# A change to a kernel

A Trainium2 kernel in raw Bass. Each change is traced through the code before it is run; then its result is given, and at the end why.

## The inputs

From the reference program:

~~~python
D_MODEL = 1024
BATCH = 1
SEQ = 256
DEPTH = 2
DEC_BATCH = 8
DEC_SEQ = 8
PAST_LEN = 2048
PAGE_SIZE = 128
MIX_WIDTH = D_MODEL
SGU_HEADS = 4
SGU_WIDTH = MIX_WIDTH // 2
SGU_HEAD_DIM = SGU_WIDTH // SGU_HEADS
CHUNK = 128
POOL_WINDOWS = (2, 4, 8, 16)
POOL_GROUPS = len(POOL_WINDOWS)
POOL_WIDTH = MIX_WIDTH - SGU_WIDTH
POOL_GROUP_DIM = POOL_WIDTH // POOL_GROUPS
POOL_BUF = max(POOL_WINDOWS) - 1
IN_WIDTH = 2 * SGU_WIDTH + POOL_WIDTH
D_FF = 7 * D_MODEL // 2
N_EXPERTS = 8
TOP_K = 2
N_DENSE = (DEPTH + 1) // 2
N_MOE = DEPTH // 2
EPS = 1e-6
kernel_name = 'hybrid_sgu_pool_adaln_decoder_step'
_drawn_inputs = setup_inputs
def setup_inputs(seed: int = 0) -> dict:
    key = jax.random.key(seed)
    ks = jax.random.split(key, 32)
    f32 = jnp.float32
    nrm = lambda k, shape, s: jax.random.normal(k, shape, f32) * s
    gain = lambda k, shape: 1.0 + nrm(k, shape, 0.02)
    return {
        'x_prompt': nrm(ks[0], (BATCH, SEQ, D_MODEL), 1.0),
        'x_sample': nrm(ks[1], (DEC_BATCH, DEC_SEQ, D_MODEL), 1.0),
        'state_pool': nrm(ks[2], (DEPTH, DEC_BATCH, POOL_BUF, POOL_WIDTH), 1.0),
        'c_prompt': nrm(ks[3], (BATCH, D_MODEL), 1.0),
        'c_sample': nrm(ks[4], (DEC_BATCH, D_MODEL), 1.0),
        'norm1_g': gain(ks[5], (DEPTH, D_MODEL)),
        'norm2_g': gain(ks[6], (DEPTH, D_MODEL)),
        'ada_w': nrm(ks[7], (DEPTH, D_MODEL, 6 * D_MODEL), 0.5 * D_MODEL ** -0.5),
        'ada_b': nrm(ks[8], (DEPTH, 6 * D_MODEL), 0.02),
        'w_in': nrm(ks[9], (DEPTH, D_MODEL, IN_WIDTH), D_MODEL ** -0.5),
        'v_norm_g': gain(ks[10], (DEPTH, SGU_WIDTH)),
        'v_norm_b': nrm(ks[11], (DEPTH, SGU_WIDTH), 0.02),
        'sgu_w': nrm(ks[12], (DEPTH, SGU_HEADS, CHUNK, CHUNK), CHUNK ** -0.5),
        'sgu_b': 1.0 + nrm(ks[13], (DEPTH, SGU_HEADS, CHUNK), 0.1),
        'pool_w': nrm(ks[14], (DEPTH, POOL_GROUPS, POOL_GROUP_DIM, POOL_GROUP_DIM), POOL_GROUP_DIM ** -0.5),
        'pool_scale': 1.0 + nrm(ks[15], (DEPTH, POOL_WIDTH), 0.1),
        'branch_a_g': gain(ks[16], (DEPTH, SGU_WIDTH)),
        'branch_b_g': gain(ks[17], (DEPTH, POOL_WIDTH)),
        'w_out': nrm(ks[18], (DEPTH, MIX_WIDTH, D_MODEL), MIX_WIDTH ** -0.5),
        'ffn_w1': nrm(ks[19], (N_DENSE, D_MODEL, D_FF), D_MODEL ** -0.5),
        'ffn_w3': nrm(ks[20], (N_DENSE, D_MODEL, D_FF), D_MODEL ** -0.5),
        'ffn_w2': nrm(ks[21], (N_DENSE, D_FF, D_MODEL), D_FF ** -0.5),
        'router_w': nrm(ks[22], (N_MOE, D_MODEL, N_EXPERTS), D_MODEL ** -0.5),
        'moe_w1': nrm(ks[23], (N_MOE, N_EXPERTS, D_MODEL, D_FF), D_MODEL ** -0.5),
        'moe_w3': nrm(ks[24], (N_MOE, N_EXPERTS, D_MODEL, D_FF), D_MODEL ** -0.5),
        'moe_w2': nrm(ks[25], (N_MOE, N_EXPERTS, D_FF, D_MODEL), D_FF ** -0.5),
        'final_g': gain(ks[26], (D_MODEL,)),
    }
def setup_inputs(seed=0):
    import zlib
    import numpy as np
    out = dict(_drawn_inputs(seed))
    spreads = {}
    factors = {'norm2_g': 3.449,
     'v_norm_g': 2.907,
     'v_norm_b': 2.82,
     'branch_a_g': 6.145,
     'branch_b_g': 6.316,
     'final_g': 2.777}
    for name, (base, spread) in spreads.items():
        noise = np.random.default_rng([zlib.crc32(name.encode()), seed]).standard_normal(out[name].shape)
        drawn = base * np.exp(spread * noise) if base else spread * noise
        out[name] = __import__('jax').numpy.asarray(drawn.astype(out[name].dtype))
    for name, factor in factors.items():
        out[name] = (out[name] * factor).astype(out[name].dtype)
    return out
~~~

## The kernel

This version passes the check below. Parts that the changes do not touch are left out, as marked.

~~~python
from contextlib import ExitStack
import numpy as np
import concourse.bass as bass
import concourse.mybir as mybir
F32 = mybir.dt.float32
F32R = mybir.dt.float32r
I32 = mybir.dt.int32
U32 = mybir.dt.uint32
ALU = mybir.AluOpType
ACT = mybir.ActivationFunctionType
AX = mybir.AxisListType
P = 128
D = 1024
KD = D // P
DEPTH = 2
NP_TOK = 256
NSEQ = 8
TS = 8
NS_TOK = NSEQ * TS
T = NP_TOK + NS_TOK
# ... lines 21 to 23 left out
ROWS = 1 + NSEQ
NMOD = 6 * KD
QROWS = 32
H = 4
# ... lines 28 to 32 left out
B = 512
KB = B // P
# ... lines 35 to 37 left out
NV = 84
R_N1, R_N2, R_ADAB, R_PS, R_AG, R_BG, R_FG = 0, 8, 16, 64, 68, 72, 76
RAW = 6
SPL = 3
EXTRA_MAX = 4
NI = E + EXTRA_MAX
AHEAD = 2
# ... lines 45 to 66 stand in the diff
for part in PARTS:
    if part[0] == "ada":
        for _ in range(part[1]):
# ... lines 70 to 77 left out
U_OF_PLAIN = [u for u, (plain, _) in enumerate(KIND) if plain]
U_OF_SPLIT = [u for u, (plain, _) in enumerate(KIND) if not plain]
U_MOE, S_MOE = len(KIND), n_split
# ... lines 81 to 87 stand in the diff
        'c_prompt': (1, D), 'c_sample': (NSEQ, D), 'norm1_g': (DEPTH, D), 'norm2_g': (DEPTH, D),
        'ada_w': (DEPTH, D, 6 * D), 'ada_b': (DEPTH, 6 * D), 'w_in': (DEPTH, D, 3 * HALF),
        'v_norm_g': (DEPTH, HALF), 'v_norm_b': (DEPTH, HALF), 'sgu_w': (DEPTH, H, P, P), 'sgu_b': (DEPTH, H, P),
        'pool_w': (DEPTH, H, P, P), 'pool_scale': (DEPTH, HALF), 'branch_a_g': (DEPTH, HALF),
        'branch_b_g': (DEPTH, HALF), 'w_out': (DEPTH, D, D), 'ffn_w1': (1, D, DFF), 'ffn_w3': (1, D, DFF),
        'ffn_w2': (1, DFF, D), 'router_w': (1, D, E), 'moe_w1': (1, E, D, DFF), 'moe_w3': (1, E, D, DFF),
        'moe_w2': (1, E, DFF, D), 'final_g': (D,),
    }
    out_shapes = [(1, NP_TOK, D), (NSEQ, TS, D), (DEPTH, 1, BUF, HALF), (DEPTH, NSEQ, BUF, HALF),
                  (DEPTH, 1, P, HALF), (DEPTH, NSEQ, TS, HALF)]
    d = {n: nc.dram_tensor(f"in_{n}", s, F32, kind="ExternalInput").ap() for n, s in shapes.items()}
    d['tok_rows'] = nc.dram_tensor("tok_rows", (T, D), F32, kind="Internal").ap()
    d['slot_rows'] = nc.dram_tensor("slot_rows", (P, NBLK), F32, kind="Internal").ap()
    d['mod_rows'] = nc.dram_tensor("mod_rows", (3, KD * ROWS, P), F32, kind="Internal").ap()
    d['item_rows'] = nc.dram_tensor("item_rows", (NI * P, D), F32, kind="Internal").ap()
# ... lines 103 to 105 left out
def write_program(nc, ctx, d, o):
    def sb(name, shape, dt=F32):
        return ctx.enter_context(nc.sbuf_tensor(name, shape, dt))
    def sem(name):
        return ctx.enter_context(nc.semaphore(name))
    vec = sb("vec", [P, DEPTH, NV])
# ... lines 112 to 114 left out
    raw = sb("raw", [P, RAW, KB, B])
# ... lines 116 to 143 left out
    sq = hf
# ... lines 145 to 147 left out
    mod = sb("mod", [P, DEPTH, NMOD, ROWS])
# ... lines 149 to 152 left out
    ones = sb("ones", [P, P])
# ... lines 154 to 228 left out
    mod_cols = [gain[:, 1, 1].rearrange("p k r -> p (k r)"),
                mod[:, 1, 3 * KD:4 * KD].rearrange("p k r -> p (k r)"),
                mod[:, 1, 5 * KD:6 * KD].rearrange("p k r -> p (k r)")]
    xrow = x[:].rearrange("p a b -> p (a b)")
    y0 = [htok[:, b, :] for b in range(NBLK)]
    y1 = [hrow[:, 0:D], hrow[:, D:2 * D], xrow[:, 0:D]]
    diag = hrow[:, 2 * D:2 * D + NBLK * P].rearrange("p (b t) -> p b t", t=P)
# ... lines 236 to 239 left out
    ps = ctx.enter_context(nc.psum_tensor("ps", [P, 8, 512], F32))
    raw_in = [sem(f"raw_in{i}") for i in range(RAW)]
    hi_ready = sem("hi_ready")
    lo_ready = sem("lo_ready")
# ... lines 244 to 256 left out
    half_in = [sem(f"half_in{i}") for i in range(RAW)]
# ... lines 258 to 265 left out
    mod_add = sem("mod_add")
    x_cp = sem("x_cp")
    x_new = sem("x_new")
# ... lines 269 to 274 stand in the diff
    sampled = sem("sampled")
    affine = sem("affine")
    hhi = sem("hhi")
# ... lines 278 to 378 left out
    def _(sp):
        def load(u, src, dst=None):
            if u >= RAW:
                plain, n = KIND[u - RAW]
                sp.wait_ge(plain_used if plain else lo_ready, n + 1)
            sp.dma_start(raw[:, u % RAW] if dst is None else dst, src).then_inc(raw_in[u % RAW], 16)
        def load_ada(g, i0, i1):
            l, part, _ = GROUPS[g]
            for i in range(i0, i1):
                u = U_OF_PLAIN[GROUP_AT[g] + i]
                if g <= FIRST_B:
                    half = [d['ada_w'][l][P * k:P * (k + 1), 0:GROUP_COLS].rearrange("p (c h n) -> p c h n", c=2, h=2)[:, :, g, :]
# ... lines 391 to 396 stand in the diff
        def load_in(l, j):
            r, c = IN_ORDER[l][j]
            load(U_OF_SPLIT[S_IN[l] + j], wblock(d['w_in'][l], r, 2 - c))
        def load_out(l, j):
            load(U_OF_SPLIT[S_OUT[l] + j], wblock(d['w_out'][l], *OUT_ORDER[j]))
        def load_first_mixer():
            load_ada(FIRST_A, 0, 4)
            load_in(0, 0)
            load_in(0, 1)
            load_ada(FIRST_B, 0, 4)
            load_in(0, 2)
            load_in(0, 3)
            load_ada(SELF_A[0], 0, 4)
            load_in(0, 4)
# ... lines 411 to 422 stand in the diff
            load_in(1, 1)
            load_ada(SELF_A[1], 6, 8)
            for j in range(2, N_IN):
                load_in(1, j)
                load_ada(SELF_B[1], 2 * j - 4, 2 * j - 2)
            for j in range(N_OUT):
                load_out(1, j)
        sp.dma_start(crow[0:1, :], d['c_prompt']).then_inc(c_in, 16)
        sp.dma_start(crow[1:ROWS, :], d['c_sample']).then_inc(c_in, 16)
        for b in range(2):
            sp.dma_start(xtok[:, b, :], d['x_prompt'][0, b * P:(b + 1) * P, :]).then_inc(x_in, 16)
        sp.dma_start(xtok[0:NS_TOK, 2, :], d['x_sample'].rearrange("b t d -> (b t) d")).then_inc(x_in, 16)
        load_first_mixer()
# ... lines 436 to 442 stand in the diff
            for j, src in enumerate(dyn_units(*w, s)):
                sp.wait_ge(lo_ready, s * 6 + (S_FFN + 4 - 6 + j - RAW + 1))
                slot = (U_FFN + 4 + j) % RAW
                sp.dma_start(raw[:, slot], src).then_inc(raw_in[slot], 16)
        for j, src in enumerate(step_units(*w, NSTEP)):
            load(U_FFN + 4 + 6 * (NSTEP - 1) + j, src)
        load_next_mixer()
        sp.wait_ge(rows_cp, 2)
        sp.dma_start(d['mod_rows'].rearrange("j q c -> q j c"), mrow[0:KD * ROWS]).then_inc(rows_out, 16)
        sp.wait_ge(pool_mm, H * DEPTH)
        sp.wait_ge(d_done, DEPTH)
        sp.wait_ge(rows_out, 16)
        for j, (wide, narrow) in enumerate(((scale_row, scale_s), (shift_row, shift_s), (gt2p, gt2s[0:NS_TOK]))):
            by_row = d['mod_rows'][j].rearrange("(k r) c -> r k c", r=ROWS)
            sp.dma_start(wide.rearrange("p (k c) -> p k c", c=P), by_row[0].partition_broadcast(P)).then_inc(rows_in, 16)
            for b in range(NSEQ):
                sp.dma_start(narrow[b * TS:(b + 1) * TS].rearrange("p (k c) -> p k c", c=P),
                             by_row[1 + b].partition_broadcast(TS)).then_inc(rows_in, 16)
        def load_item(i, e):
            w = (d['moe_w1'][0, e], d['moe_w3'][0, e], d['moe_w2'][0, e])
            def put(j, src, s=None):
                n = i * N_FFN + (S_MOE + j - RAW + 1)
                sp.wait_ge(lo_ready, n if s is None else n + s * 6)
                slot = (U_MOE + j) % RAW
                sp.dma_start(raw[:, slot], src).then_inc(raw_in[slot], 16)
            for j, src in enumerate(step_units(*w, 0)):
                put(j, src)
            with sp.Fori(1, NSTEP) as s:
# ... lines 471 to 474 left out
        sp.wait_ge(plain_used, n_plain)
        with sp.Fori(0, E) as e:
            load_item(e, e)
        sp.wait_ge(routed, 1)
        n_items = sp.value_load(table[0:1, EXTRA_MAX:EXTRA_MAX + 1], min_val=E, max_val=E + EXTRA_MAX)
        with sp.If(n_items > E):
            with sp.Fori(E, n_items) as i:
                ex = sp.value_load(table[0:1, bass.ds(i - E, 1)], min_val=0, max_val=E - 1)
                load_item(i, ex)
            sp.nop()
        for b in range(NBLK):
            n = BLK[b]
            sp.wait_ge(y_done, b + 1)
            dst = o[0][0, b * P:(b + 1) * P, :] if b < 2 else o[1].rearrange("b t d -> (b t) d")
            sp.dma_start(dst, y1[b][0:n]).then_inc(y_stored, 16)
        sp.wait_ge(y_stored, 16 * NBLK)
        sp.wait_ge(stored, 16 * DEPTH * 3)
        sp.wait_ge(v_stored, 16 * DEPTH * 2)
    @block.gpsimd
    def _(gp):
        steps = [0]
        def step(ins):
            steps[0] += 1
            ins.then_inc(pool_step, 1)
            gp.wait_ge(pool_step, steps[0])
# ... lines 500 to 508 left out
        step(g.affine_select(out=ident[:], in_=ident[:], compare_op=ALU.not_equal, fill=1.0, base=0,
                             pattern=[[-1, P]], channel_multiplier=1))
# ... lines 511 to 535 left out
        gp.wait_ge(plain_used, GROUP_AT[FIRST_B + 1])
# ... lines 537 to 539 left out
        for l in range(DEPTH):
# ... lines 541 to 550 left out
            if l == 0:
                for j in range(DEPTH):
                    gp.dma_start(o[3][j, :, 0:BUF - TS, :], d['state_pool'][j, :, TS:BUF, :]).then_inc(stored, 16)
                gp.wait_ge(prep_cp, 5)
                step(g.affine_select(out=gw[:], in_=gw[:], compare_op=ALU.is_ge, fill=0.0, base=0,
# ... lines 556 to 561 stand in the diff
            gp.wait_ge(st_cp, l + 1)
            gp.dma_start(o[2][l, 0], pst[NS_TOK:NS_TOK + BUF]).then_inc(stored, 16)
            gp.dma_start(o[3][l, :, BUF - TS:, :], pst[0:NS_TOK]).then_inc(stored, 16)
# ... lines 565 to 573 left out
        for k in range(0, KD, 2):
            gp.wait_ge(x_new, 2 * KD // 2 + k // 2 + 1)
            g.tensor_tensor(xs_scaled[:, k:k + 2, :].rearrange("p k (b t) -> p k b t", t=TS),
                            x[:, k:k + 2, NP_TOK:T].rearrange("p k (b t) -> p k b t", t=TS),
                            gain[:, 1, 1, k:k + 2, 1:ROWS].unsqueeze(3).to_broadcast([P, 2, NSEQ, TS]),
# ... lines 579 to 630 left out
        gp.wait_ge(lo_ready, n_items * N_FFN + (S_MOE - 4))
# ... lines 632 to 636 left out
    def _(act):
        a = nc.scalar
        cur = [0]
        def hi(s, n=None):
            u = U_OF_SPLIT[s]
            act.wait_ge(raw_in[u % RAW], 16 * (u // RAW + 1))
            if s >= SPL:
                act.wait_ge(split_used, s - SPL + 1)
            a.activation(w_hi[:, s % SPL], raw[:, u % RAW], ACT.Copy).then_inc(hi_ready, 1)
        def hi_loop(u0, s0, j, t, per):
            act.wait_ge(raw_in[(u0 + j) % RAW], t * 16 + 16 * ((u0 + j) // RAW + 1))
            act.wait_ge(split_used, per + (s0 + j - SPL + 1))
            a.activation(w_hi[:, (s0 + j) % SPL], raw[:, (u0 + j) % RAW], ACT.Copy).then_inc(hi_ready, 1)
        def hi_to(s):
            while cur[0] < s:
                hi(cur[0])
                cur[0] += 1
# ... lines 654 to 661 left out
        def ada_rows(g):
            act.wait_ge(plain_used, GROUP_AT[g + 1])
            if g >= 1:
                act.wait_ge(row_tr, g)
            a.activation(modrow[:], ps[:, ROW_BANK[g], :], ACT.Copy).then_inc(row_out, 1)
        def std(n, bank, width):
            act.wait_ge(ssum, n + 1)
            a.activation(stdt[:], ps[:, bank, 0:T], ACT.Sqrt, scale=1.0 / width, bias=eps[:]).then_inc(std_ready, 1)
        def first_std():
# ... lines 671 to 680 left out
            a.activation(v_std[0:NS_TOK, 2:3], v_mv[0:NS_TOK, 2, 0:1], ACT.Sqrt, scale=1.0 / D,
                         bias=eps[0:NS_TOK]).then_inc(std_ready, 1)
        def norm_std(l, which):
            n = 2 * l + which
            for k in range(0, KD, 2):
# ... lines 686 to 691 left out
                a.activation(sq[:, k:k + 2, :], x[:, k:k + 2, :], ACT.Square).then_inc(sq_ready, 1)
            std(4 * l + 3 * which, 0, D)
        def norm_affine(l, which):
            n = 2 * l + which
            for b in range(KD // 2):
# ... lines 697 to 699 left out
                for k in (2 * b, 2 * b + 1):
                    a.activation(hf[:, k, 0:NP_TOK], hf[:, k, 0:NP_TOK], ACT.Identity,
                                 scale=gain[:, l, which, k, 0:1],
                                 bias=mod[:, l, 3 * KD * which + k, 0:1]).then_inc(affine, 1)
# ... lines 704 to 710 left out
        def mix_hi(l, k0, n_mix):
            for k in range(0, H, 2):
                act.wait_ge(mixed, n_mix + k // 2 + 1)
                a.activation(h_hi[:, k0 + k:k0 + k + 2, 0:T], hf[:, k0 + k:k0 + k + 2, :], ACT.Copy).then_inc(mixed_hi, 1)
        def yb_copy(l, gi):
            act.wait_ge(pool_mm, H * l + gi + 1)
            a.activation(yb[:, gi, :], ps[:, POOL_BANK[gi], 0:T], ACT.Copy,
                         scale=vec[:, l, R_PS + gi:R_PS + gi + 1]).then_inc(yb_done, 1)
# ... lines 719 to 732 left out
        def pool_norm(l):
            act.wait_ge(yb_done, H * (l + 1))
            for k in range(0, H, 2):
                a.activation(uT[:, k:k + 2, :], yb[:, k:k + 2, :], ACT.Square).then_inc(sq_ready, 1)
            act.wait_ge(v_var, l + 1)
            a.activation(v_std[:], v_mv[:, :, 1], ACT.Sqrt, bias=eps[:]).then_inc(v_sd, 1)
# ... lines 739 to 772 left out
        def mixer(l):
            act.wait_ge(split_used, S_IN[l] + N_IN)
            a.activation(uT[:], ps[:, 0:H, 0:T], ACT.Gelu_apprx_tanh).then_inc(u_out, 1)
            if l:
                ada_rows(SELF_B[1])
            mix_hi(l, H, 4 * l)
            hi_to(S_OUT[l] + 2)
            if l:
                act.wait_ge(rows_tr, 1)
                a.activation(s_rows[0:ROWS], ps[0:ROWS, 6, 3 * P:3 * P + E], ACT.Copy).then_inc(rows_cp, 1)
                a.activation(mrow[0:KD * ROWS], ps[0:KD * ROWS, 6, 0:3 * P].rearrange("p (j c) -> p j c", c=P),
                             ACT.Copy).then_inc(rows_cp, 1)
            if l == 0:
                ada_rows(SELF_B[0])
            hi_to(S_OUT[l] + 3)
            act.wait_ge(ya_done, l + 1)
            for k in range(0, H, 2):
                a.activation(sq[:, k:k + 2, :], uT[:, k:k + 2, :], ACT.Square).then_inc(sq_ready, 1)
            std(4 * l + 2, 0, HALF)
            mix_hi(l, 0, 4 * l + 2)
            hi_to(S_OUT[l] + N_OUT)
            if l == 0:
                hi_to(S_FFN + 1)
# ... lines 796 to 799 left out
        ada_rows(FIRST_A)
        hi_to(S_IN[0] + 1)
        first_hi(0)
        hi_to(S_IN[0] + 3)
        ada_rows(FIRST_B)
# ... lines 805 to 811 left out
            a.activation(silu_t[:], ps[:, 0:KB, 0:T], ACT.Silu).then_inc(f_silu, 1)
        def ffn_hi(used, mul, out=g_hi):
            act.wait_ge(split_used, used)
# ... lines 815 to 820 stand in the diff
        hi_to(s0 + 6)
        ffn_hi(s0 + 4, 1)
        act.dma_start(rw[:], d['router_w'][0].rearrange("(k p) e -> p k e", p=P)).then_inc(rw_in, 16)
        u1, s1 = U_FFN + 4, S_FFN + 4
# ... lines 825 to 834 left out
        hi_to(cur[0] + 2)
        act.wait_ge(f_lo, 6)
        ffn_silu(s1 + 32)
        hi_to(cur[0] + 3)
        ffn_hi(s1 + 34, 7, h_hi)
        hi_to(cur[0] + 1)
# ... lines 841 to 853 left out
        a.activation(tok_sb[:], tok_ss[:, 0, :], ACT.Identity, scale=1.0 / D, bias=eps[:]).then_inc(tok_sq, 1)
        for b in range(NBLK):
            tok_square(b, 1)
        for b in range(NBLK):
            n = BLK[b]
            act.wait_ge(tok_sq, NBLK + 2 + b)
            a.activation(tok_sd[0:n, b:b + 1], tok_ss[0:n, 1, b:b + 1], ACT.Sqrt, scale=1.0 / D,
                         bias=tok_sb[0:n, b:b + 1]).then_inc(tok_std, 1)
# ... lines 862 to 872 left out
        for b in range(NBLK):
# ... lines 874 to 877 left out
            a.activation(x_tok[0:n, b, HALF:D], ps[0:n, 4 + b, :], ACT.Copy).then_inc(xtok_cp, 1)
# ... lines 879 to 887 left out
        def e_item(i, last):
            def e_up(j, s=None):
                k = i * N_FFN if s is None else i * N_FFN + s * 6
                turn = i * (N_FFN // RAW) if s is None else i * (N_FFN // RAW) + s
                hi_loop(U_MOE, S_MOE, j, turn, k)
            def e_silu_step(s):
                act.wait_ge(split_used, i * N_FFN + (S_MOE + 2) if s is None else i * N_FFN + s * 6 + (S_MOE - 2 + 2))
                act.wait_ge(e_mu, i * NSTEP + 1 if s is None else i * NSTEP + s + 1)
# ... lines 896 to 911 left out
            act.wait_ge(split_used, i * N_FFN + (S_MOE + N_FFN - 4))
            if last:
                gt_split(i * NSTEP + NSTEP, gt2_hi)
                e_up(N_FFN - 1)
                for c in range(2):
                    act.wait_ge(split_used, i * N_FFN + (S_MOE + N_FFN - 1 + c))
# ... lines 918 to 924 left out
            act.wait_ge(split_used, i * N_FFN + (S_MOE + N_FFN - 1))
            act.wait_ge(y_free, i + 1)
            a.activation(e_y[:, 0:B], ps[:, 3, :], ACT.Copy)
            act.wait_ge(split_used, i * N_FFN + (S_MOE + N_FFN))
            a.activation(e_y[:, B:D], ps[:, 4, :], ACT.Copy).then_inc(y_cp, 1)
# ... lines 930 to 937 left out
        def y_norm(b):
# ... lines 939 to 942 left out
            a.activation(y_sd[0:n, b:b + 1], y_ss[0:n, b:b + 1], ACT.Sqrt, scale=1.0 / D,
                         bias=eps[0:n]).then_inc(y_std, 1)
# ... lines 945 to 947 left out
    def _(ve):
# ... lines 949 to 951 left out
        def step(ins):
            steps[0] += 1
            ins.then_inc(dve, 1)
            ve.wait_ge(dve, steps[0])
        def lo(s):
            u = U_OF_SPLIT[s]
            ve.wait_ge(hi_ready, s + 1)
            v.tensor_tensor(w_lo[:, s % SPL], raw[:, u % RAW], w_hi[:, s % SPL].bitcast(F32),
                            ALU.subtract).then_inc(lo_ready, 1)
        def lo_loop(u0, s0, j, per):
            ve.wait_ge(hi_ready, per + (s0 + j + 1))
            v.tensor_tensor(w_lo[:, (s0 + j) % SPL], raw[:, (u0 + j) % RAW], w_hi[:, (s0 + j) % SPL].bitcast(F32),
                            ALU.subtract).then_inc(lo_ready, 1)
# ... lines 965 to 975 left out
        v.tensor_copy(cT[:, :, 0:ROWS],
                      ps[:, 0, 0:KD * ROWS].rearrange("p (k r) -> p k r", r=ROWS)).then_inc(prep_cp, 1)
# ... lines 978 to 988 left out
        v.tensor_copy(vec[:], ps[:, 1, 0:DEPTH * NV].rearrange("p (l n) -> p l n", n=NV)).then_inc(prep_cp, 1)
# ... lines 990 to 997 left out
            v.tensor_copy(gw[:, 1], ps[:, 5, :].rearrange("p (h t) -> p h t", t=P)).then_inc(prep_cp, 1)
        def ada_add(g):
            ve.wait_ge(row_tr, g + 1)
# ... lines 1001 to 1006 stand in the diff
                                biases.rearrange("p (j m) -> p j m", m=4).unsqueeze(3).to_broadcast([P, 4, 4, ROWS]),
                                ALU.add).then_inc(mod_add, 1)
                return
            rows = ps[:, TURN_BANK[g], :].rearrange("p (m q c r) -> p q c m r", m=4, q=2, c=2)
            out = mod[:, l, chunks, :].rearrange("p (c h m) r -> p h c m r", c=2, h=2)[:, g]
            bias = biases.rearrange("p (c h m) -> p h c m", c=2, h=2)[:, g]
            step(v.tensor_tensor(out, rows[:, 0, :, :, 0:ROWS], bias.unsqueeze(3).to_broadcast([P, 2, 4, ROWS]), ALU.add))
            v.tensor_tensor(out, out, rows[:, 1, :, :, 0:ROWS], ALU.add).then_inc(mod_add, 1)
        def first_gain(half):
            ve.wait_ge(mod_add, half + 1)
            k = 4 * half
            step(v.scalar_tensor_tensor(out=gain[:, 0, 0, k:k + 4], in0=mod[:, 0, KD + k:KD + k + 4, :], scalar=1.0,
                                        in1=vec[:, 0, R_N1 + k:R_N1 + k + 4].unsqueeze(2).to_broadcast([P, 4, ROWS]),
                                        op0=ALU.add, op1=ALU.mult))
        def ada_gain(l, which):
            ve.wait_ge(mod_add, (SELF_B[l] if which else NEXT) + 1)
            r = (R_N1, R_N2)[which]
            c = (3 * which + 1) * KD
            step(v.scalar_tensor_tensor(out=gain[:, l, which], in0=mod[:, l, c:c + KD, :], scalar=1.0,
                                        in1=vec[:, l, r:r + KD].unsqueeze(2).to_broadcast([P, KD, ROWS]),
# ... lines 1027 to 1030 left out
        def norm_scale(n, k):
            v.tensor_tensor(hf[:, k:k + 2, :], x[:, k:k + 2, :],
                            rstd[:].unsqueeze(1).to_broadcast([P, 2, T]), ALU.mult).then_inc(scaled, 1)
            ve.wait_ge(scaled, 4 * n + k // 2 + 1)
        def norm(l, which):
# ... lines 1036 to 1038 left out
            def scale_pair(b):
# ... lines 1040 to 1043 left out
                gn = gain[:, l, which, k:k + 2, 1:ROWS].unsqueeze(3).to_broadcast([P, 2, NSEQ, TS])
# ... lines 1045 to 1158 left out
        def branch_lo(k0, n_mix):
            for k in range(0, H, 2):
                ve.wait_ge(mixed_hi, n_mix + k // 2 + 1)
                v.tensor_tensor(h_lo[:, k0 + k:k0 + k + 2, 0:T], hf[:, k0 + k:k0 + k + 2, :],
                                h_hi[:, k0 + k:k0 + k + 2, 0:T].bitcast(F32), ALU.subtract).then_inc(h_ready, 1)
        def mixer(l):
# ... lines 1165 to 1181 left out
            v.tensor_tensor(uT[:], uT[:], gated, ALU.mult).then_inc(ya_done, 1)
# ... lines 1183 to 1219 left out
        def project_out(l):
            s = S_OUT[l]
            lo_to(s + 4)
            for c in range(2):
                if l == 0:
                    lo_to(S_FFN + 1 + c)
# ... lines 1226 to 1235 left out
        ve.wait_ge(ssum, 1)
        for k in range(0, KD, 2):
            step(v.tensor_tensor(hf[:, k:k + 2, :], x[:, k:k + 2, :],
                                 ps[:, 0, 0:T].unsqueeze(1).to_broadcast([P, 2, T]), ALU.mult))
# ... lines 1240 to 1252 left out
        def ffn_add(c, used, own):
            ve.wait_ge(split_used, used)
            ve.wait_ge(f_add, own)
            half = facc[:, 4 * c:4 * c + 4, :]
# ... lines 1257 to 1262 stand in the diff
        lo_to(s0 + 6)
        ffn_mul(s0 + 4, 1)
        ffn_lo(1)
# ... lines 1266 to 1340 left out
        v.tensor_tensor(upto[:, 2:, :], upto[:, 1:2, :].to_broadcast([P, 2, E]),
                        chosen[:, 1:2, :].to_broadcast([P, 2, E]), ALU.add).then_inc(chosen_r, 1)
# ... lines 1343 to 1348 left out
        step(v.scalar_tensor_tensor(out=own0[:], in0=rank[:, :, 0], scalar=1.0, in1=chosen[:, :, 0],
                                    op0=ALU.add, op1=ALU.mult))
# ... lines 1351 to 1419 left out
        def e_item(i, last, first=False):
            def e_lo_unit(j, s=None):
                lo_loop(U_MOE, S_MOE, j, i * N_FFN if s is None else i * N_FFN + s * 6)
            def e_mul(s):
                if s is None:
                    ve.wait_ge(split_used, i * N_FFN + (S_MOE + 4))
                    ve.wait_ge(e_si, i * NSTEP + 1)
                else:
                    ve.wait_ge(split_used, i * N_FFN + s * 6 + (S_MOE - 2 + 4))
# ... lines 1429 to 1513 left out
    def _(pe):
        t_ = nc.tensor
# ... lines 1516 to 1519 left out
        def warm(n):
            for _ in range(n):
                t_.matmul(ps[:, 7, 0:P], ones[:], ones[:], start=True, stop=True)
# ... lines 1523 to 1525 left out
        for k in range(KD):
            ins = t_.transpose(ps[:, 0, k * ROWS:(k + 1) * ROWS], cs_row[:, k * P:(k + 1) * P], ident[0:ROWS, 0:ROWS])
        ins.then_inc(prep_tr, 1)
        def ada(g, i0, i1):
            n_units = GROUPS[g][2]
            for i in range(i0, i1):
                if i == 0 and g > FIRST_B:
                    pe.wait_ge(row_out, g)
                u = U_OF_PLAIN[GROUP_AT[g] + i]
                pe.wait_ge(raw_in[u % RAW], 16 * (u // RAW + 1))
# ... lines 1536 to 1542 stand in the diff
        def ada_tr(g):
            pe.wait_ge(row_out, g + 1)
            if g >= 1:
                pe.wait_ge(mod_add, g)
# ... lines 1547 to 1559 stand in the diff
                pe.wait_ge(x_cp, k - 1)
            for b in range(NBLK):
                n = BLK[b]
                ins = t_.transpose(ps[:, 2 + k % 2, b * P:b * P + n], xtok[0:n, b, k * P:(k + 1) * P], ident[0:n, 0:n])
            ins.then_inc(prep_tr, 1)
        pe.wait_ge(prep_cp, 1)
        ada(FIRST_A, 0, 2)
# ... lines 1567 to 1571 left out
        for b in range(NBLK):
            n = BLK[b]
            ins = t_.matmul(ps[:, 0, b * P:b * P + n], ones[0:n, :], diag[0:n, b, 0:n], start=True, stop=True)
        ins.then_inc(ssum, 1)
        ada(FIRST_A, 2, 4)
        pe.wait_ge(prep_cp, 2)
        ada_tr(FIRST_A)
        warm(8)
        def buffer_tr(l):
            if l == 0:
                pe.wait_ge(buf_in, 16)
                pe.wait_ge(mod_add, FIRST_B + 1)
# ... lines 1584 to 1600 left out
        def unit(s):
            pe.wait_ge(lo_ready, s + 1)
# ... lines 1603 to 1628 left out
        def project_in_first():
# ... lines 1630 to 1636 left out
            pe.wait_ge(lo_ready, s + 1)
# ... lines 1638 to 1640 left out
            for k in range(KB):
                if k == 1:
                    ada(FIRST_B, 3, 4)
                if k == 2:
                    ada_tr(FIRST_B)
# ... lines 1646 to 1651 left out
            pe.wait_ge(lo_ready, s + 3)
# ... lines 1653 to 1655 left out
            for k in range(KB):
                if k == 1:
                    buffer_tr(1)
                if k == 2:
                    pe.wait_ge(prep_cp, 4)
                    ada(SELF_A[0], 0, 2)
                ins = in_products(0, 3, w, k)
            ins.then_inc(split_used, 1)
            ada(SELF_A[0], 2, 4)
# ... lines 1665 to 1669 left out
            ada(SELF_A[0], 4, 6)
# ... lines 1671 to 1675 left out
            ada(SELF_A[0], 6, 8)
            w = unit(s + 4)
            pe.wait_ge(st_cp, 1)
            pe.wait_ge(yb_done, H)
            for k in range(KB):
                ins = in_products(0, 4, w, k)
# ... lines 1682 to 1689 stand in the diff
            ins.then_inc(split_used, 1)
        def by_pairs(n, w, bank0):
            wh, wl = w
            for b in range(KB // 2):
                for wt, ht, ready in ((wh, h_hi, hhi), (wh, h_lo, None), (wl, h_hi, None)):
                    if ready is None:
# ... lines 1696 to 1698 left out
                    for k in (2 * b, 2 * b + 1):
                        for m in range(4):
                            ins = t_.matmul(ps[:, bank0 + m, 0:T], wt[:, k, m * P:(m + 1) * P], ht[:, k, 0:T],
                                            start=(k == 0 and ready is not None), stop=False)
            ins.then_inc(split_used, 1)
        def by_parts(s, turn):
            wh, wl = w_hi[:, s % SPL], w_lo[:, s % SPL]
            pe.wait_ge(hi_ready, s + 1)
            for q, (wt, ht) in enumerate(((wh, h_hi), (wh, h_lo), (wl, h_hi))):
                if q == 2:
                    pe.wait_ge(lo_ready, s + 1)
                for k in range(KB):
# ... lines 1711 to 1714 left out
                    if q == 1 and k == 2:
                        ada_tr(turn)
# ... lines 1717 to 1720 left out
        def project_in_next():
            s = S_IN[1]
            by_pairs(2, unit(s), 0)
            ada(SELF_A[1], 6, 8)
            by_parts(s + 1, SELF_A[1])
            for j in range(2, N_IN):
                if j == 3 or j == 5:
                    ada(SELF_B[1], 2 * j - 6, 2 * j - 4)
                if j == 2:
                    pe.wait_ge(mod_add, SELF_A[1] + 1)
# ... lines 1731 to 1736 left out
                if j == 4:
# ... lines 1738 to 1740 left out
                    mix_pool(1, 3)
                    ada(SELF_B[1], 2, 4)
                    pe.wait_ge(st_cp, 2)
# ... lines 1744 to 1750 stand in the diff
                ins.then_inc(split_used, 1)
        def state_rows(l):
            for gi in range(H):
# ... lines 1754 to 1767 left out
        def mod_rows():
            pe.wait_ge(gain_ready, 1)
            for j in range(3):
                t_.transpose(ps[0:KD * ROWS, 6, j * P:(j + 1) * P], mod_cols[j], ident[:])
            for k in range(KD):
                ins = t_.matmul(ps[0:ROWS, 6, 3 * P:3 * P + E], mod[:, 1, 3 * KD + k, :], rw[:, k, :], start=(k == 0),
# ... lines 1774 to 1780 stand in the diff
            for h in range(H):
                mix_gate(l, h)
                if l and h == 0:
# ... lines 1784 to 1791 stand in the diff
                                ident[:])
        def sample_logits(k0, k1):
            for k in range(k0, k1):
# ... lines 1795 to 1797 left out
        def block_logits(b, k0, k1):
            for k in range(k0, k1):
# ... lines 1800 to 1802 left out
        def logits(k0, k1):
            block_logits(0, k0, k1)
            sample_logits(k0, k1)
            return block_logits(1, k0, k1)
        def first_rows(part):
# ... lines 1808 to 1813 left out
            elif part == NBLK:
                block_logits(0, 0, KB)
            elif part == NBLK + 1:
                sample_logits(0, KB)
            elif part == NBLK + 2:
                block_logits(1, 0, KB)
        def project_out(l):
            s = S_OUT[l]
            if l:
                pe.wait_ge(mod_add, SELF_B[1] + 1)
                pe.wait_ge(rows_cp, 2)
            else:
                pe.wait_ge(mod_add, SELF_A[0] + 1)
                pe.wait_ge(row_out, SELF_B[0] + 1)
            for q, (r, c) in enumerate(OUT_ORDER):
                wh, wl = unit(s + q)
                if q == 1:
                    pe.wait_ge(std_ready, 4 * l + 3)
                    pe.wait_ge(mod_add, SELF_B[l] + 1)
# ... lines 1833 to 1840 left out
                if q < N_OUT - 1:
                    for k in range(KB):
                        if q == 0 and k == 3:
                            pe.wait_ge(ya_done, l + 1)
                            if l == 0:
                                ada_tr(SELF_B[0])
                            sum_squares(12 * l + 2, 0, H, 0)
# ... lines 1848 to 1858 left out
        project_in_first()
        mixer(0)
        project_out(0)
# ... lines 1862 to 1872 stand in the diff
                for m in range(4):
                    mc = slice(m * P, (m + 1) * P)
                    out = ps[:, bank0 + m, 0:T]
# ... lines 1876 to 1888 left out
        def ffn_unit(j, per):
            pe.wait_ge(lo_ready, per + (S_FFN + 4 + j + 1))
            sl = (S_FFN + 4 + j) % SPL
            return w_hi[:, sl], w_lo[:, sl]
        for j in range(4):
# ... lines 1894 to 1900 stand in the diff
            up(*unit(S_FFN + j), j % 2, 4 * (j // 2), j < 2, NEXT if j == 1 else None)
        def ffn_down(s):
            pe.wait_ge(f_lo, s)
# ... lines 1904 to 1920 left out
        down(*unit(S_FFN + 40), 0, h_hi, h_lo)
        pe.wait_ge(f_add, 14)
        wh, wl = unit(S_FFN + 41)
# ... lines 1924 to 1933 left out
        sum_squares(8, 0, KD, 0)
        ada(SELF_A[1], 0, 6)
# ... lines 1936 to 1963 left out
        t_.matmul(ranks[:, 3 * E:4 * E], ones[last, :], chosen[last, 2, :], start=False, stop=True).then_inc(rank_mm, 1)
# ... lines 1965 to 1988 left out
        def e_item(i, first=False):
            def e_unit(j, s=None):
                k = i * N_FFN if s is None else i * N_FFN + s * 6
                pe.wait_ge(lo_ready, k + (S_MOE + j + 1))
# ... lines 1993 to 2071 left out
~~~

## The check

Each version is built for the chip and then run in the instruction-level simulator with its race detector on. The run must end, and the outputs must be finite and agree with the reference within bounds. A version can fail by a data race, a semaphore race, a deadlock, NaN or inf, wrong values, a read of memory that it has not written, or a refusal by the build. The simulator fills memory that was never written with NaN and refuses most reads of bytes that still belong to an earlier tile.

## Change 1, to the kernel above

~~~diff
--- before.py
+++ after.py
@@ -45,22 +45,23 @@
 PAD = 4
 N_IN, N_OUT, N_FFN = 6, 4, 6 * NSTEP
 GROUP_COLS = 4 * B
-GROUPS = [(0, 0, 4), (0, 0, 4), (0, 1, 8), (0, 2, 8), (1, 0, 8), (1, 1, 8), (1, 2, 8)]
+GROUPS = [(0, 0, 4), (0, 0, 4), (0, 1, 8), (0, 2, 4), (0, 2, 4), (1, 0, 8), (1, 1, 8), (1, 2, 8)]
 GROUP_AT = [sum(n for _, _, n in GROUPS[:g]) for g in range(len(GROUPS) + 1)]
 FIRST_A, FIRST_B = 0, 1
-SELF_A, SELF_B = [2, 5], [3, 6]
-NEXT = 4
+SELF_A, SELF_B = [2, 6], [3, 7]
+GATE2, NEXT = 4, 5
+CHUNK = {SELF_B[0]: 4, GATE2: 5}
 IN_ORDER = [[(0, 0), (0, 1), (1, 0), (1, 1), (0, 2), (1, 2)], [(0, 0), (1, 0), (0, 1), (1, 1), (0, 2), (1, 2)]]
 FIRST_MIXER = [("ada", 4), ("in", 0, 2), ("ada", 4), ("in", 0, 2), ("ada", 4), ("in", 0, 1), ("ada", 4), ("in", 0, 1),
-               ("ada", 4), ("out", 0, 1), ("ada", 2), ("out", 0, 1), ("ada", 2), ("out", 0, 2)]
+               ("ada", 4), ("out", 0, N_OUT)]
 NEXT_MIXER = [("in", 1, 1), ("ada", 6), ("in", 1, 1), ("ada", 2)] + [("in", 1, 1), ("ada", 2)] * 4 + [("out", 1, N_OUT)]
-PARTS = FIRST_MIXER + [("ffn", 0, 2), ("ada", 8), ("ffn", 0, N_FFN - 2)] + NEXT_MIXER
+PARTS = FIRST_MIXER + [("ffn", 0, 2), ("ada", 10), ("ffn", 0, 1), ("ada", 2), ("ffn", 0, N_FFN - 3)] + NEXT_MIXER
 OUT_ORDER = [(1, 1), (1, 0), (0, 0), (0, 1)]
 POOL_BANK = [1, 2, 3, 2]
 LAST_BANK = [(0, 1), (6, 7), (2, 5)]
 XS_BANK, XS_BANK0, LOGIT_BANK, RANK_BANK, IDX_BANK = (6, 7), (3, 7), 3, 7, 5
-ROW_BANK = [6, 7, 7, 7, 7, 7, 7]
-TURN_BANK = [5, 7, 5, 1, 5, 5, 5]
+ROW_BANK = [6, 7, 7, 7, 6, 7, 7, 7]
+TURN_BANK = [5, 7, 5, 1, 4, 5, 5, 5]
 KIND = []
 START, START_S = {}, {}
 n_plain = n_split = 0
@@ -81,7 +82,7 @@
 S_IN = [START_S["in", l] for l in range(DEPTH)]
 S_OUT = [START_S["out", l] for l in range(DEPTH)]
 S_FFN = START_S["ffn", 0]
-U_FFN = U_OF_SPLIT[S_FFN + 2] - 2
+U_FFN = U_OF_SPLIT[S_FFN + 4] - 4
 def build_program(nc):
     shapes = {
         'x_prompt': (1, NP_TOK, D), 'x_sample': (NSEQ, TS, D), 'state_pool': (DEPTH, NSEQ, BUF, HALF),
@@ -269,6 +270,7 @@
     row_sq = sem("row_sq")
     diag_ready = sem("diag_ready")
     sq_ready = sem("sq_ready")
+    sq_paired = sem("sq_paired")
     ssum = sem("ssum")
     std_ready = sem("std_ready")
     scaled = sem("scaled")
@@ -391,6 +393,9 @@
                             for k in (2 * i, 2 * i + 1)]
                     load(u, half[0], raw[:, u % RAW, 0:2])
                     sp.dma_start(raw[:, u % RAW, 2:4], half[1]).then_inc(half_in[u % RAW], 16)
+                elif g in CHUNK:
+                    load(u, d['ada_w'][l][2 * P * i:2 * P * (i + 1), D * CHUNK[g]:D * (CHUNK[g] + 1)].rearrange(
+                        "(q p) n -> p q n", p=P), raw[:, u % RAW].rearrange("p (q c) n -> p q (c n)", q=2))
                 else:
                     load(u, d['ada_w'][l][P * i:P * (i + 1), GROUP_COLS * part:GROUP_COLS * (part + 1)],
                          raw[:, u % RAW].rearrange("p k n -> p (k n)"))
@@ -411,12 +416,8 @@
             load_ada(SELF_A[0], 4, 8)
             load_in(0, 5)
             load_ada(SELF_B[0], 0, 4)
-            load_out(0, 0)
-            load_ada(SELF_B[0], 4, 6)
-            load_out(0, 1)
-            load_ada(SELF_B[0], 6, 8)
-            load_out(0, 2)
-            load_out(0, 3)
+            for j in range(N_OUT):
+                load_out(0, j)
         def load_next_mixer():
             load_in(1, 0)
             load_ada(SELF_A[1], 0, 6)
@@ -436,7 +437,10 @@
         w = (d['ffn_w1'][0], d['ffn_w3'][0], d['ffn_w2'][0])
         for j, src in enumerate(step_units(*w, 0)):
             if j == 2:
-                load_ada(NEXT, 0, 8)
+                load_ada(GATE2, 0, 4)
+                load_ada(NEXT, 0, 6)
+            if j == 3:
+                load_ada(NEXT, 6, 8)
             load(U_OF_SPLIT[S_FFN + j], src)
         sp.wait_ge(plain_used, GROUP_AT[NEXT + 1])
         with sp.Fori(1, NSTEP) as s:
@@ -556,6 +560,9 @@
                                      pattern=[[0, DEPTH * H], [1, P]], channel_multiplier=-1))
                 g.affine_select(out=gs[:], in_=gs[:], compare_op=ALU.is_ge, fill=0.0, base=P - NS_TOK,
                                 pattern=[[0, DEPTH * H], [1, NS_TOK]], channel_multiplier=-1).then_inc(masked, 1)
+            for k in range(0, H, 2):
+                gp.wait_ge(sq_ready, 12 * l + k // 2 + 1)
+                g.tensor_tensor(uT[:, k, :], uT[:, k, :], uT[:, k + 1, :], ALU.add).then_inc(sq_paired, 1)
             gp.wait_ge(v_done, l + 1)
             gp.dma_start(o[4][l, 0], v_norm[:, 1, :]).then_inc(v_stored, 16)
             gp.dma_start(o[5][l].rearrange("b t c -> (b t) c"), v_norm[NS_TOK:P, 2, :]).then_inc(v_stored, 16)
@@ -815,6 +822,8 @@
             act.wait_ge(f_mul, mul)
             a.activation(out[:, 0:KB, :], g_f[:], ACT.Copy).then_inc(f_hi, 1)
         s0 = S_FFN
+        ada_rows(GATE2)
+        hi_to(s0 + 3)
         ada_rows(NEXT)
         hi_to(s0 + 4)
         ffn_silu(s0 + 2)
@@ -1001,6 +1010,13 @@
             l, part, _ = GROUPS[g]
             chunks = slice(2 * KD * part, 2 * KD * (part + 1))
             biases = vec[:, l, R_ADAB + 2 * KD * part:R_ADAB + 2 * KD * (part + 1)]
+            if g in CHUNK:
+                rows = ps[:, TURN_BANK[g], :].rearrange("p (m q h r) -> p q h m r", m=4, q=2, h=2)[:, :, :, :, 0:ROWS]
+                out = mod[:, l, KD * CHUNK[g]:KD * (CHUNK[g] + 1), :].rearrange("p (h m) r -> p h m r", h=2)
+                bias = vec[:, l, R_ADAB + KD * CHUNK[g]:R_ADAB + KD * (CHUNK[g] + 1)].rearrange("p (h m) -> p h m", h=2)
+                step(v.tensor_tensor(out, rows[:, 0], bias.unsqueeze(3).to_broadcast([P, 2, 4, ROWS]), ALU.add))
+                v.tensor_tensor(out, out, rows[:, 1], ALU.add).then_inc(mod_add, 1)
+                return
             if g > FIRST_B:
                 rows = ps[:, TURN_BANK[g], :].rearrange("p (m j r) -> p j m r", m=4, j=4)[:, :, :, 0:ROWS]
                 v.tensor_tensor(mod[:, l, chunks, :].rearrange("p (j m) r -> p j m r", m=4), rows,
@@ -1257,6 +1273,7 @@
             v.tensor_tensor(half, half, ps[:, 4 * c:4 * c + 4, 0:T], ALU.add).then_inc(f_add, 1)
         s0, s1, u1 = S_FFN, S_FFN + 4, U_FFN + 4
         v.memset(facc[:], 0.0).then_inc(f_add, 2)
+        ada_add(GATE2)
         lo_to(s0 + 3)
         ada_add(NEXT)
         ada_gain(1, 0)
@@ -1536,7 +1553,7 @@
                 if g <= FIRST_B:
                     pe.wait_ge(half_in[u % RAW], 16 * (u // RAW + 1))
                 for j in range(4):
-                    k = 2 * i + j // 2 if g <= FIRST_B else i
+                    k = 2 * i + j // 2 if n_units == 4 else i
                     ins = t_.matmul(ps[QROWS * j:QROWS * (j + 1), ROW_BANK[g], :], cT[:, k, :], raw[:, u % RAW, j, :],
                                     start=(i == 0), stop=(i == n_units - 1))
                 ins.then_inc(plain_used, 1)
@@ -1547,13 +1564,18 @@
             for m in range(4):
                 ins = t_.transpose(ps[:, TURN_BANK[g], m * P:(m + 1) * P], modrow[:, m * P:(m + 1) * P], ident[:])
             ins.then_inc(row_tr, 1)
-        def sum_squares(n_sq, k0, k1, bank, of=sq):
+        def sum_squares(n_sq, k0, k1, bank):
             for k in range(k0, k1):
                 if k % 2 == 0:
                     pe.wait_ge(sq_ready, n_sq + (k - k0) // 2 + 1)
-                ins = t_.matmul(ps[:, bank, 0:T], ones[:], of[:, k, :], start=(k == k0), stop=(k == k1 - 1))
+                ins = t_.matmul(ps[:, bank, 0:T], ones[:], sq[:, k, :], start=(k == k0), stop=(k == k1 - 1))
             ins.then_inc(ssum, 1)
         warm(10)
+        def sum_pairs(n, bank):
+            for k in range(0, H, 2):
+                pe.wait_ge(sq_paired, n + k // 2 + 1)
+                ins = t_.matmul(ps[:, bank, 0:T], ones[:], uT[:, k, :], start=(k == 0), stop=(k == H - 2))
+            ins.then_inc(ssum, 1)
         pe.wait_ge(x_in, 16 * N_X)
         for k in range(KD):
             if k >= 2:
@@ -1682,8 +1704,8 @@
             ins.then_inc(split_used, 1)
             pe.wait_ge(prep_cp, 5)
             ada_tr(SELF_A[0])
-            ada(SELF_B[0], 0, 4)
-            sum_squares(0, 0, H, 4, uT)
+            ada(SELF_B[0], 0, 2)
+            sum_pairs(0, 4)
             w = unit(s + 5)
             for k in range(KB):
                 ins = in_products(0, 5, w, k)
@@ -1744,7 +1766,7 @@
                     pe.wait_ge(yb_done, 2 * H)
                 if j == 5:
                     pe.wait_ge(v_out, 2)
-                    sum_squares(12, 0, H, 4, uT)
+                    sum_pairs(2, 4)
                 w = unit(s + j)
                 for k in range(KB):
                     ins = in_products(1, j, w, k)
@@ -1774,7 +1796,7 @@
                                 stop=(k == KD - 1))
             ins.then_inc(rows_tr, 1)
         def mixer(l):
-            ada(SELF_B[l], 6 if l else 4, 8 if l else 6)
+            ada(SELF_B[l], 6 if l else 2, 8 if l else 4)
             pe.wait_ge(masked, 1)
             pe.wait_ge(v_done, l + 1)
             pe.wait_ge(u_out, l + 1)
@@ -1784,8 +1806,6 @@
                     ada_tr(SELF_B[1])
                 if l and h == H - 2:
                     mod_rows()
-                if l == 0 and h == 0:
-                    ada(SELF_B[0], 6, 8)
         def x_transpose(b, k):
             n = BLK[b]
             return t_.transpose(ps[0:n, 4 * (k // KB) + b, (k % KB) * P:(k % KB + 1) * P], x[:, k, b * P:b * P + n],
@@ -1862,11 +1882,14 @@
         pe.wait_ge(x_new, 2)
         sum_squares(4, 0, KD, 0)
         pe.wait_ge(x_new, 4)
-        ada(NEXT, 0, 6)
+        ada(GATE2, 0, 4)
+        ada(NEXT, 0, 2)
         def up(wh, wl, r, bank0, fresh=False, turn=None):
             for k in range(KB):
                 kk = r * KB + k
-                if turn is not None and k == 2:
+                if turn is not None and k == 1:
+                    ada(turn, 6, 8)
+                if turn is not None and k == 3:
                     ada_tr(turn)
                 if fresh:
                     pe.wait_ge(h_ready, 8 + kk // 2 + 1)
@@ -1894,7 +1917,8 @@
             if j == 2:
                 pe.wait_ge(mod_add, NEXT + 1)
             if j == 1:
-                ada(NEXT, 6, 8)
+                ada_tr(GATE2)
+                ada(NEXT, 2, 6)
             if j == 0:
                 by_pairs(1, unit(S_FFN), 0)
                 continue
~~~

### Trace

1. The diff, hunk by hunk.
 - Tables: layer 0's gate/scale group splits into SELF_B[0] (group 3, 4 units) and GATE2 (group 4, 4 units), and NEXT becomes 5. PARTS, ROW_BANK and TURN_BANK follow.
 - `U_FFN`: now `U_OF_SPLIT[S_FFN + 4] - 4`.
 - New semaphore `sq_paired`.
 - SP: chunk loads as `[P, q, (c n)]`. `load_out(0, j)` is joined into one loop. GATE2 and NEXT 0..5 load before ffn unit 2, and NEXT 6, 7 before ffn unit 3.
 - Pool: adds pairs of `uT`.
 - ACT: `ada_rows(GATE2)`, `hi_to(s0 + 3)`.
 - DVE: a chunk branch in `ada_add`, and `ada_add(GATE2)`.
 - PE: the `k` index in `ada`, `sum_pairs`, and moved `ada`/`ada_tr` calls.

2. Group counts. FIRST_MIXER's ada total is 4+4+4+4+4 = 20, which matches 4+4+8+4. PARTS then has 10 + 2 = 12 for GATE2 plus NEXT, and NEXT_MIXER has 6+2+8 = 16. The SP order agrees: ffn0, ffn1, G0-3, N0-5, ffn2, N6, N7, ffn3. The tables and the loads name the same sequence.

3. Chunk layout. Load `i` brings rows 256i..256i+255. Raw row j = (q, c) holds k-tile 2i+q and column half c. PE uses `k = 2 * i + j // 2 if n_units == 4`, which is q = j//2. After the transpose the free index is m·128 + 32j + r, and `"p (m q h r) -> p q h m r"` splits it that way. The result is row q=0 plus bias, then plus q=1, into chunk rows (h m). The first add is a `step`, so the second reads finished data. Chunk 4 is what `ada_gain(0, 1)` reads (c = 4·KD). The values are right.

4. Is `uT` ordered in the pair sums? ACT writes squares with `sq_ready`, and Pool waits 12l+1 and 12l+2. Counts per layer are 2 + 2 + 4 + 4 = 12, so layer 1 starts at 12. Pool increments `sq_paired` to 1, 2 and then 3, 4. PE waits `n + k // 2 + 1` with n = 0 and 2. The next writer, Gelu into `uT`, waits `split_used` at `S_IN[l] + N_IN`, which PE increments after `sum_pairs`; by the Trainium skill's TensorE page, matmuls complete in program order. Each Pool core touches its own partitions, and the pairs are disjoint columns. Pool reads SBUF only. This hunk closes.

5. Could the Pool insertion deadlock? It follows `prep_cp, 5`, which PE already awaits before this sum, and precedes `v_done`. No printed wait makes `yb_done` depend on Pool work after it. Lines 541 to 550 are left out.

6. PE/ACT/DVE handshake for GATE2. PE's `ada(NEXT, 0, 2)` waits `row_out` 5, given by ACT's `ada_rows(GATE2)`, which needs `plain_used` at GROUP_AT[5] and `row_tr` 4. At j == 1, `ada_tr(GATE2)` needs `row_out` 5 and `mod_add` 4, and raises `row_tr` to 5. DVE's `ada_add(GATE2)` follows. `ada_rows(NEXT)` waits `row_tr` 5; `ada_tr(NEXT)` at k == 3 waits `row_out` 6 and `mod_add` 5. No cycle appears in the printed waits. Banks: GATE2 rows go to 6 and the turn to 4, after `x_new, 4`; `up` reaches banks 4 to 7 only at j == 2, after `mod_add, NEXT + 1`. The banks are guarded.

7. Slot reuse through `load`. Let ffn2 have unit number U. Then ffn0 = U-12, ffn1 = U-11, G0-3 = U-10..U-7, N0-5 = U-6..U-1, N6 = U+1, N7 = U+2, ffn3 = U+3. Since U_OF_SPLIT[S_FFN+4] = U+4, U_FFN = U. Units given to `load` look up `KIND[u - RAW]`: N0 waits for lo of ffn0, N2 for G0, ffn2 for N0, N6 for N1, ffn3 for N3. These are correct by construction.

8. Slot reuse in the dynamic loop, which does not use `KIND`. It has
 `sp.wait_ge(lo_ready, s * 6 + (S_FFN + 4 - 6 + j - RAW + 1))` and `slot = (U_FFN + 4 + j) % RAW`.
 At s = 1 the wait is S_FFN + j - 1. The earlier occupant is unit U-2+j:
 - j=0: N4, j=1: N5, plain.
 - j=2: U, which is ffn2, split index S_FFN+2, so `lo_ready` S_FFN+3 is needed. The wait gives S_FFN+1.
 - j=3: N6, j=4: N7, plain.
 - j=5: ffn3, needs S_FFN+4; the wait gives S_FFN+4.
 Before the change ffn2 sat at U+2, met at j=4, where the wait gives S_FFN+3. The formula assumed that both late ffn units are adjacent; two NEXT units now stand between them. From s = 2 on, every occupant is six split units back and the formula holds.

9. Does another wait cover j=2? Before the loop stands `sp.wait_ge(plain_used, GROUP_AT[NEXT + 1])`, satisfied by PE's `ada(NEXT, 6, 8)`. That call is now inside `up` for j = 1 at k == 1. There PE has awaited `unit(S_FFN + 1)`, i.e. `lo_ready` S_FFN+2, `h_ready` of the norm, `row_out` 5 and raw loads. DVE does `lo(S_FFN + 2)` after `ada_add(GATE2)`, and its increment is the S_FFN+3 one. PE asks for S_FFN+3 only at j = 2, later.

10. Could an indirect chain carry it? The N6 and N7 loads wait on N1 and N2. ACT's `hi(S_FFN + 2)` follows `ada_rows(GATE2)`, but PE's next `row_out` wait, 6, is at k == 3, after NEXT 7 is consumed. `h_ready` increments belong to the norm, ahead of this part of DVE's stream. `mod_add, NEXT + 1` would imply the lo, but PE takes it at j == 2. SP's own last load, ffn3, waits for N3's use. Part of `up` is left out (lines 1876 to 1888), but the printed waits order neither ACT's read nor DVE's read of raw slot U % 6 before the s=1, j=2 DMA writes it.

11. Likely timing: ffn2 lands before N6 and N7, so its hi and lo may well finish in time and the numbers stay right. The order is still absent: the DMA write races with the `w_hi` copy and the `w_lo` subtraction.

12. Weighing: layouts, banks, pair sums and handshakes hold. The one fault is the SP loop's stale wait at s=1, j=2, needing S_FFN+3 and getting S_FFN+1. The forecast is a data race on `raw`, reported by the detector; the residual doubt is a hidden wait or a schedule that masks it.

Verdict before the run: it fails with a data race (chance of passing: 12 in 100).

### Result

The version failed with a data race.

~~~text
RaceCondition: Single-core race (core 0)
WRITE(raw) without proper synchronization with prior op READ(raw) which is DVE instruction #184, but this WRITE is only synchronized with DVE instructions through #179. The current op is SDMA packets on HWDGE queue of SP (qSPDynamicHW) engines 0,1,2,3,4,5,6,7,8,9,10,11,12,13,14,15 (#61 on engine 0).
Prior Instruction I-1907 : DVE TensorTensor wait:S[hi_ready]>=13 out=[dt.float32r@w_lo_set:[[6144, 128], [1, 2048]]] in=[dt.float32@raw_set:[[12288, 128], [1, 2048]], dt.float32@w_hi_set:[[6144, 128], [1, 2048]]] op=AluOpType.subtract  update:S[lo_ready]++1
Current Instruction I-178 :  SP DMACopy wait:S[lo_ready]>=R[SP_tmp_175] out=[dt.float32@raw_set:[[12288, 128], [512, 4], [1, 512]], R64[SP_bcreg0_lo:SP_bcreg0_hi]] in=[dt.float32@in_ffn_w3_set:R[SP_tmp_164][[3584, 128], [458752, 4], [1, 512]], R64[SP_bcreg0_lo:SP_bcreg0_hi]] queue=qSPDynamicHW mode=Copy oob_is_err=True cce_op=AluOpType.bypass single_packet=False ant_dge_precooked=True  update:S[raw_in0]+=16
~~~

## Trying a fix

Step 8 found it. `S_FFN` is 10, so DVE #184, waiting `hi_ready` 13, is `lo(S_FFN + 2)` on unit 42 in slot 0. The SP write to `raw_in0` is s=1, j=2, waiting for 11. It must wait for `lo_ready` 13 once, before the loop; raising the formula would over-wait from s=2.

~~~diff
--- before.py
+++ after.py
@@ -444,4 +444,5 @@
             load(U_OF_SPLIT[S_FFN + j], src)
         sp.wait_ge(plain_used, GROUP_AT[NEXT + 1])
+        sp.wait_ge(lo_ready, S_FFN + 3)
         with sp.Fori(1, NSTEP) as s:
             for j, src in enumerate(dyn_units(*w, s)):
~~~

The subtraction that raises `lo_ready` to 13 follows the `w_hi` copy through `hi_ready`, so both reads of slot 0 precede the new write. ffn2, ffn3 and all NEXT units are issued before this wait, and DVE needs nothing from the loop to get there, so no cycle appears. The other s=1 occupants are covered by `plain_used` or the j=5 wait. The main risk is a later fault in left-out lines that this race hid. Chance of passing: 88 in 100.

The patched version passed the check.

The pass confirms that the race is gone and that the forecast risk of a later fault in left-out lines did not come true; the patched version was not run on a chip. The patch cures the fault and keeps the change. At s = 1 the j = 0 and j = 1 loads, whose slots `plain_used` had already freed, now also stand behind the new wait. A wait on PE before `ada(turn, 6, 8)` would be another place, untested.

## Why change 1 failed

The rule is that a write to a raw slot must be ordered after the slot's last read, by its own wait or by an earlier one. The formula in the loop gives that order by itself only where the previous occupant lies six split units back. Before the change ffn 2 stood at `U_FFN` + 2 and was met at j = 4, where the formula gives `S_FFN` + 3.

The Trainium skill's architecture page says engines synchronize only through semaphores, so a chip could overwrite the weights before they are split (not run).

The trace in hindsight. The forecast of a data race was right, and step 8 decided it. Steps 9 and 10 rightly found no printed wait that carries the order, although step 10 notes that part of `up` is left out; the result settles that doubt for DVE. The message names no ACT read. Step 5 left lines 541 to 550 open; since the patched version passed with the Pool insertion kept, no deadlock arose there. Step 11's guess that the numbers likely stay right was not tested.

To carry over. When plain loads move between split loads in a shared ring of slots, recompute for the first trip of any loop with a closed-form wait which unit last held each slot, and check that this wait, or another one before the write, orders the write after that unit's last read.
